# A change to a kernel

A Trainium2 kernel in raw Bass. Each change is traced through the code before it is run; then its result is given, and at the end why.

## The inputs

From the reference program:

~~~python
D_MODEL = 1024
BATCH = 1
SEQ = 512
DEPTH = 1
PLE_DIM = 256
D_FF = 2816
POOL_WIDTH = 512
POOL_WINDOWS = (2, 4, 8, 16)
POOL_GROUPS = len(POOL_WINDOWS)
POOL_GROUP_DIM = POOL_WIDTH // POOL_GROUPS
HEAD_DIM = 64
N_Q_HEADS = 8
N_KV_HEADS = 2
Q_PER_KV = N_Q_HEADS // N_KV_HEADS
ATTN_WIDTH = N_Q_HEADS * HEAD_DIM
KV_WIDTH = N_KV_HEADS * HEAD_DIM
WINDOW = 128
BLOCK = 128
MIX_IN = POOL_WIDTH + ATTN_WIDTH + 2 * KV_WIDTH
MIX_OUT = POOL_WIDTH + ATTN_WIDTH
EPS = 1e-6
NEG_INF = -1e30
kernel_name = "hymba_pool_swa_sink_macaron_ple"
_drawn_inputs = setup_inputs
def setup_inputs(seed: int = 0) -> dict:
    key = jax.random.key(seed)
    ks = jax.random.split(key, 24)
    f32 = jnp.float32
    def w(k, shape, fan_in):
        return jax.random.normal(k, shape, f32) * (fan_in ** -0.5)
    def gain(k, shape):
        return 1.0 + 0.05 * jax.random.normal(k, shape, f32)
    L = DEPTH
    return {
        "x": jax.random.normal(ks[0], (BATCH, SEQ, D_MODEL), f32),
        "p": jax.random.normal(ks[1], (DEPTH, BATCH, SEQ, PLE_DIM), f32),
        "ffn1_norm": gain(ks[2], (L, D_MODEL)),
        "ffn1_w_gate": w(ks[3], (L, D_MODEL, D_FF), D_MODEL),
        "ffn1_w_up": w(ks[4], (L, D_MODEL, D_FF), D_MODEL),
        "ffn1_w_down": w(ks[5], (L, D_FF, D_MODEL), D_FF),
        "mix_norm": gain(ks[6], (L, D_MODEL)),
        "w_in": w(ks[7], (L, D_MODEL, MIX_IN), D_MODEL),
        "pool_w": w(ks[8], (L, POOL_GROUPS, POOL_GROUP_DIM, POOL_GROUP_DIM), POOL_GROUP_DIM),
        "pool_scale": gain(ks[9], (L, POOL_WIDTH)),
        "q_norm": gain(ks[10], (L, HEAD_DIM)),
        "k_norm": gain(ks[11], (L, HEAD_DIM)),
        "attn_sinks": jax.random.normal(ks[12], (L, N_Q_HEADS), f32),
        "pool_out_norm": gain(ks[13], (L, POOL_WIDTH)),
        "attn_out_norm": gain(ks[14], (L, ATTN_WIDTH)),
        "w_out": w(ks[15], (L, MIX_OUT, D_MODEL), MIX_OUT),
        "ffn2_norm": gain(ks[16], (L, D_MODEL)),
        "ffn2_w_gate": w(ks[17], (L, D_MODEL, D_FF), D_MODEL),
        "ffn2_w_up": w(ks[18], (L, D_MODEL, D_FF), D_MODEL),
        "ffn2_w_down": w(ks[19], (L, D_FF, D_MODEL), D_FF),
        "ple_norm": gain(ks[20], (L, D_MODEL)),
        "w_ple_gate": w(ks[21], (L, D_MODEL, D_MODEL), D_MODEL),
        "w_ple_proj": w(ks[22], (L, PLE_DIM, D_MODEL), PLE_DIM),
    }
def setup_inputs(seed=0):
    import zlib
    import numpy as np
    out = dict(_drawn_inputs(seed))
    spreads = {}
    factors = {'attn_sinks': 6.033, 'ffn2_norm': 4.132, 'ple_norm': 8.0}
    for name, (base, spread) in spreads.items():
        noise = np.random.default_rng([zlib.crc32(name.encode()), seed]).standard_normal(out[name].shape)
        drawn = base * np.exp(spread * noise) if base else spread * noise
        out[name] = __import__('jax').numpy.asarray(drawn.astype(out[name].dtype))
    for name, factor in factors.items():
        out[name] = (out[name] * factor).astype(out[name].dtype)
    return out
~~~

## The kernel

This version passes the check below. Parts that the changes do not touch are left out, as marked.

~~~python
from contextlib import ExitStack
import concourse.bass as bass
from concourse import mybir
F32 = mybir.dt.float32
F32R = mybir.dt.float32r
ALU = mybir.AluOpType
ACT = mybir.ActivationFunctionType
P = 128
EPS = 1e-6
NEG = -1e30
POOL_WINDOWS = (2, 4, 8, 16)
SLOTS = 4
CHUNK = 1024
def layer(nc, x, p, ffn1_norm, ffn1_w_gate, ffn1_w_up, ffn1_w_down, mix_norm, w_in, pool_w, pool_scale,
          q_norm, k_norm, attn_sinks, pool_out_norm, attn_out_norm, w_out, ffn2_norm, ffn2_w_gate,
          ffn2_w_up, ffn2_w_down, ple_norm, w_ple_gate, w_ple_proj, out):
    _, S, D = x.shape
    FF = ffn1_w_gate.shape[2]
    HD = q_norm.shape[1]
    NQ = attn_sinks.shape[1]
    KD = D // P
    NB = S // P
    NF = FF // P
    G = len(POOL_WINDOWS)
    QP = NQ // 2
    PAD = max(POOL_WINDOWS)
    HALF = KD // 2
    GAINS = 4 * KD + 2 * G + QP + 2
    GU = 2 * NF
    DH = NF // 2
    FFN = GU + 2 * DH
    FFN1 = 0
    MIX = FFN1 + FFN
    C_K, C_Q, C_V, C_Q3 = MIX, MIX + 1, MIX + 4, MIX + 5
    C_U = MIX + 6
    C_POOLW = C_U + G
    C_WP = C_POOLW + 1
    C_WA = C_WP + HALF
    FFN2 = C_WA + HALF
    PROJ = FFN2 + FFN
    PLE = PROJ + 2
    CHUNKS = PLE + KD
    TWO_PART = {C_Q, C_Q + 1, C_Q + 2, C_Q3} | {C_WA + i for i in range(HALF)}
    QUADS = NF // 2
    def loads_of(slot, c0, quad=0):
        extra = sum(1 for c in TWO_PART if c <= c0 and c % SLOTS == slot)
        return 16 * (c0 // SLOTS + 1 + extra) + 16 * quad
    es = ExitStack()
    with es:
        def sb(name, shape, dt=F32, stack=es):
            return stack.enter_context(nc.sbuf_tensor(name, shape, dt))
        def sem(name):
            return es.enter_context(nc.semaphore(name))
# ... lines 54 to 67 left out
        mask = sb("mask", [P, 2, P])
        inv_count = sb("inv_count", [P, PAD])
        gain = sb("gain", [P, GAINS])
        gain_qk = sb("gain_qk", [P, 1])
# ... lines 72 to 83 left out
        with ExitStack() as phase:
# ... lines 85 to 89 left out
            v_lo = sb("v_lo", [P, NB, P], F32R, stack=phase)
            head_rstd = sb("head_rstd", [P, 2, S], stack=phase)
            win = sb("win", [P, 4, PAD + S], stack=phase)
            d_hi = sb("d_hi", [P, G, S], F32R, stack=phase)
            d_lo = sb("d_lo", [P, G, S], F32R, stack=phase)
            probs = sb("probs", [P, 2, NQ, 2 * P], stack=phase)
            pr_hi = sb("pr_hi", [P, 4, S], F32R, stack=phase)
            pr_lo = sb("pr_lo", [P, 4, S], F32R, stack=phase)
        with ExitStack() as phase:
            proj = sb("proj", [P, NB, D], stack=phase)
            gate = sb("gate", [P, NB, P * HALF], stack=phase)
            rstd_nat = sb("rstd_nat", [P, NB], stack=phase)
        probs_flat = probs[:].rearrange("p a n k -> p (a n k)")
        qk = [probs_flat[:, i * S:(i + 1) * S] for i in range(1 + QP)]
        qk_sq = [probs_flat[:, (5 + i) * S:(6 + i) * S] for i in range(3)]
        bank = [es.enter_context(nc.psum_tensor(f"bank{i}", [P, S], F32)) for i in range(8)]
        x_loaded = [sem(f"x_loaded{i}") for i in range(4)]
        p_loaded, gains_loaded, sinks_loaded = sem("p_loaded"), sem("gains_loaded"), sem("sinks_loaded")
        raw_loaded = [sem(f"raw_loaded{i}") for i in range(SLOTS)]
        w_hi_done, w_ready, w_used = sem("w_hi_done"), sem("w_ready"), sem("w_used")
        pool_consts, ident_ready, dve_consts = sem("pool_consts"), sem("ident_ready"), sem("dve_consts")
        gain1_loaded, gain_turned, gain1_ready, gain_ready = (
            sem("gain1_loaded"), sem("gain_turned"), sem("gain1_ready"), sem("gain_ready"))
        x_turned = sem("x_turned")
        p_turned, p_hi_done, p_ready = sem("p_turned"), sem("p_hi_done"), sem("p_ready")
        x_ready, h_hi_done, h_ready = sem("x_ready"), sem("h_hi_done"), sem("h_ready")
        sq_done, sumsq_added, stat_done, ln_done, rstd_ready = (
            sem("sq_done"), sem("sumsq_added"), sem("stat_done"), sem("ln_done"), sem("rstd_ready"))
        gate_scaled, silu_done, act_made, act_hi_done, act_ready = (
            sem("gate_scaled"), sem("silu_done"), sem("act_made"), sem("act_hi_done"), sem("act_ready"))
        down_done = sem("down_done")
        qk_scaled, qk_sq_done, head_ms_done, head_ln_done, head_rstd_ready = (
            sem("qk_scaled"), sem("qk_sq_done"), sem("head_ms_done"), sem("head_ln_done"), sem("head_rstd_ready"))
        qk_normed, qk_hi_done, qk_ready, kz_zeroed = (
            sem("qk_normed"), sem("qk_hi_done"), sem("qk_ready"), sem("kz_zeroed"))
        v_scaled, v_turned, v_hi_done, v_ready = sem("v_scaled"), sem("v_turned"), sem("v_hi_done"), sem("v_ready")
        u_scaled, win_step, win_summed = sem("u_scaled"), sem("win_step"), sem("win_summed")
        d_made, d_hi_done, d_ready = sem("d_made"), sem("d_hi_done"), sem("d_ready")
        pool_done, pool_hi_done, pool_sq_done, pool_ready, pool_summed = (
            sem("pool_done"), sem("pool_hi_done"), sem("pool_sq_done"), sem("pool_ready"), sem("pool_summed"))
        pool_stat, pool_ln, pool_rstd = sem("pool_stat"), sem("pool_ln"), sem("pool_rstd")
        s_done, s_taken, max_ready, exp_done, p_normed = (
            sem("s_done"), sem("s_taken"), sem("max_ready"), sem("exp_done"), sem("p_normed"))
        pr_turned, pr_hi_done, pr_ready = sem("pr_turned"), sem("pr_hi_done"), sem("pr_ready")
        pv_done, y_made, y_hi_done, y_sq_done, y_ready, y_folded, y_summed = (
            sem("pv_done"), sem("y_made"), sem("y_hi_done"), sem("y_sq_done"), sem("y_ready"), sem("y_folded"),
            sem("y_summed"))
        y_stat, y_ln, y_rstd = sem("y_stat"), sem("y_ln"), sem("y_rstd")
        wp_even, wp_added, wa_even = sem("wp_even"), sem("wp_added"), sem("wa_even")
        proj_kept = sem("proj_kept")
        ple_stat, ple_ln, ple_rstd = sem("ple_stat"), sem("ple_ln"), sem("ple_rstd")
        x_back, gate_tok, gate_ready, out_ready, out_stored = (
            sem("x_back"), sem("gate_tok"), sem("gate_ready"), sem("out_ready"), sem("out_stored"))
        dve_chain = sem("dve_chain")
        block = es.enter_context(nc.Block())
        def f32(ap):
            return ap.bitcast(F32)
        def halves(n):
            return ([4, 5, 6, 7], [0, 1, 2, 3]) if n == 0 else ([0, 1, 2, 3], [4, 5, 6, 7])
        def down_steps(eng, first, step):
            step(0, first % SLOTS, None)
            loops = (DH - 3) // SLOTS
            with eng.Fori(0, loops) as quad:
                for j in range(SLOTS):
                    step(1 + j, (first + 1 + j) % SLOTS, quad)
            for ch in range(1 + SLOTS * loops, DH):
                step(ch, (first + ch) % SLOTS, None)
        @block.sync
        def _(sp):
            def put(c, slot, parts, quad=None):
                if quad is not None:
                    sp.wait_ge(w_ready, (quad - 1) * SLOTS + c + 1)
                elif c >= SLOTS:
                    sp.wait_ge(w_ready, c - SLOTS + 1)
                for dst, src in parts:
                    sp.dma_start(dst, src).then_inc(raw_loaded[slot], 16)
            def ring(slot, cols, a):
                return raw[:, slot, 0:cols].rearrange("p (k c) -> p k c", k=a)
            def gate_up(c, w, f, quad=None):
                slot = c % SLOTS
                put(c, slot, [(ring(slot, CHUNK, KD),
                               w[0].rearrange("(k p) c -> p k c", p=P)[:, :, bass.ts(f, P)])], quad)
            def load_ffn(c0, w_gate, w_up, w_down, first_quad):
# ... lines 173 to 179 left out
                for half in range(2):
                    first = c0 + GU + half * DH
                    def step(ch, slot, quad):
                        q = 0 if quad is None else quad
                        put(first + ch, slot, [(ring(slot, CHUNK, 2),
                                                wd[:, bass.ds((q * SLOTS + ch) * 2, 2),
                                                   half * HALF * P:(half + 1) * HALF * P])], q)
                    down_steps(sp, first, step)
            x_v = x[0].rearrange("(b p) c -> p b c", p=P)
            W = D // 4
            def load_x(i):
                sp.dma_start(x_nat[:, :, i * W:(i + 1) * W], x_v[:, :, i * W:(i + 1) * W]).then_inc(x_loaded[i], 16)
# ... lines 192 to 218 left out
            def load_in(c, col):
                put(c, c % SLOTS, [(ring(c % SLOTS, CHUNK, KD), w_in_v[:, :, col:col + P])])
            def load_q(c, t):
                put(c, c % SLOTS, [(ring(c % SLOTS, CHUNK, KD)[:, :, g * HD:(g + 1) * HD],
                                    w_in_v[:, :, o_q + (g * QP + t) * HD:o_q + (g * QP + t + 1) * HD])
                                   for g in range(2)])
# ... lines 225 to 229 left out
            for g in reversed(range(G)):
                load_in(C_U + G - 1 - g, g * P)
            put(C_POOLW, C_POOLW % SLOTS, [(ring(C_POOLW % SLOTS, G * P, G), pool_w[0].rearrange("g c d -> c g d"))])
            for i in range(HALF):
                c = C_WP + i
# ... lines 235 to 246 left out
                                    [:, :, half * S:(half + 1) * S])])
            for half in range(2):
                for i in range(HALF):
                    c = PLE + half * HALF + i
                    put(c, c % SLOTS, [(ring(c % SLOTS, CHUNK, 2), w_ple_gate[0].rearrange("(k p) c -> p k c", p=P)
                                        [:, 2 * i:2 * i + 2, half * S:(half + 1) * S])])
            for half in range(2):
                for b in range(NB):
                    sp.wait_ge(out_ready, half * NB + b + 1)
                    sp.dma_start(out[0, b * P:(b + 1) * P, half * S:(half + 1) * S],
                                 proj[:, b, half * S:(half + 1) * S]).then_inc(out_stored, 16)
            sp.wait_ge(out_stored, 16 * 2 * NB)
        @block.gpsimd
        def _(pool):
            pool.memset(ident[:], 0.0).then_inc(pool_consts, 1)
            pool.wait_ge(pool_consts, 1)
            pool.affine_select(out=ident[:], in_=ident[:], compare_op=ALU.not_equal, fill=1.0, base=0,
                               pattern=[[-1, P]], channel_multiplier=1).then_inc(ident_ready, 1)
            def lo_of(slot, count):
                pool.wait_ge(w_hi_done, count)
                pool.tensor_tensor(w_lo[:, slot, :], raw[:, slot, :], f32(w_hi[:, slot, :]),
                                   ALU.subtract).then_inc(w_ready, 1)
            for c in range(SLOTS):
                lo_of(c, c + 1)
            pool.memset(mask[:], 0.0).then_inc(pool_consts, 1)
            pool.wait_ge(pool_consts, 2)
            pool.affine_select(out=mask[:, 0, :], in_=mask[:, 0, :], compare_op=ALU.is_gt, fill=NEG, base=0,
                               pattern=[[1, P]], channel_multiplier=-1).then_inc(pool_consts, 1)
            pool.affine_select(out=mask[:, 1, :], in_=mask[:, 1, :], compare_op=ALU.is_ge, fill=NEG, base=0,
                               pattern=[[-1, P]], channel_multiplier=1).then_inc(pool_consts, 1)
            with pool.Fori(1, C_POOLW // SLOTS) as quad:
                for slot in range(SLOTS):
                    lo_of(slot, quad * SLOTS + slot + 1)
            steps = 0
            for i in range(G):
                w = POOL_WINDOWS[G - 1 - i]
                pool.wait_ge(u_scaled, i + 1)
                if i:
                    pool.wait_ge(d_made, i)
                width, src = 1, win[:, i % 2, :]
                while width < w:
                    dst = win[:, 2 + (width.bit_length() - 1) % 2, :]
                    ins = pool.tensor_tensor(dst[:, PAD:], src[:, PAD:], src[:, PAD - width:PAD + S - width], ALU.add)
                    width, src = 2 * width, dst
                    if width < w:
                        steps += 1
                        ins.then_inc(win_step, 1)
                        pool.wait_ge(win_step, steps)
                ins.then_inc(win_summed, 1)
                lo_of(i, C_POOLW + i + 1)
            def pool_sum(i):
                pool.wait_ge(pool_sq_done, i + 1)
                if i > 1:
                    pool.wait_ge(pool_summed, i - 1)
                pool.tensor_tensor(sumsq[:], sumsq[:], rstd[:], ALU.add).then_inc(pool_summed, 1)
            def y_sum(b):
                pool.wait_ge(y_sq_done, 2 * b + 2)
                pool.tensor_tensor(tmp[:, 2, 0:2 * P], tmp[:, 2, 0:2 * P], tmp[:, 2, 2 * P:], ALU.add)\
                    .then_inc(y_folded, 1)
                pool.wait_ge(y_folded, b + 1)
                pool.tensor_tensor(tmp[:, 3, b * P:(b + 1) * P], tmp[:, 2, 0:P], tmp[:, 2, P:2 * P], ALU.add)\
                    .then_inc(y_summed, 1)
            y_sum(0)
            pool_sum(1)
            y_sum(1)
            pool_sum(2)
            pool_sum(3)
            lo_of(0, C_WP + HALF)
            y_sum(2)
            lo_of(1, C_WA + 1)
            lo_of(2, C_WA + 2)
            y_sum(3)
            lo_of(3, C_WA + 3)
            with pool.Fori(C_WA // SLOTS + 1, CHUNKS // SLOTS) as quad:
                for slot in range(SLOTS):
                    lo_of(slot, quad * SLOTS + slot + 1)
            for c in range(CHUNKS // SLOTS * SLOTS, CHUNKS):
                lo_of(c % SLOTS, c + 1)
        @block.scalar
        def _(act):
            def split(c, slot=None, quad=0):
                slot = c % SLOTS if slot is None else slot
                act.wait_ge(raw_loaded[slot], loads_of(slot, c, quad))
                if c >= SLOTS:
                    act.wait_ge(w_used, c - SLOTS + 1 + SLOTS * quad)
                nc.scalar.activation(w_hi[:, slot, :], raw[:, slot, :], ACT.Copy).then_inc(w_hi_done, 1)
            def h_round(ph, d):
                act.wait_ge(x_ready, ph * KD + d + 1)
                if ph == 2 and d == HALF:
                    act.wait_ge(w_used, C_WA + HALF)
                if ph == 2 and d == 0:
                    act.wait_ge(w_used, C_WP + HALF)
                nc.scalar.activation(h_hi[:, d, :], x_t[:, d, :], ACT.Copy,
                                     scale=gain[:, ph * KD + d:ph * KD + d + 1]).then_inc(h_hi_done, 1)
            def h_square(ph, d):
                act.wait_ge(x_ready, ph * KD + d + 1)
                if d == 0:
                    if ph == 2:
                        act.wait_ge(pool_stat, 1)
                    nc.scalar.activation(sumsq[:], x_t[:, 0, :], ACT.Square).then_inc(sq_done, 1)
                    return
                if d >= 3:
                    act.wait_ge(sumsq_added, ph * (KD - 1) + d - 2)
                nc.scalar.activation(tmp[:, 2 + d % 2, :], x_t[:, d, :], ACT.Square).then_inc(sq_done, 1)
            def rsqrt(dst, src, n, ln_sem, ln_count, out_sem):
                nc.scalar.activation(dst, src, ACT.Ln, scale=1.0 / n, bias=eps[:, 0:1]).then_inc(ln_sem, 1)
                act.wait_ge(ln_sem, ln_count)
                nc.scalar.activation(dst, dst, ACT.Exp, scale=-0.5).then_inc(out_sem, 1)
            def rstd_of(ph, b):
                act.wait_ge(stat_done, ph + 1)
                rsqrt(rstd[:], bank[b][:], D, ln_done, ph + 1, rstd_ready)
            def swiglu(n, f, quad=0):
                count = n * NF + f + 1 + 2 * quad
                act.wait_ge(gate_scaled, count)
                nc.scalar.activation(tmp[:, 2 * (f % 2), :], tmp[:, 2 * (f % 2), :], ACT.Silu).then_inc(silu_done, 1)
                act.wait_ge(act_made, count)
                nc.scalar.activation(act_hi[:, f + 2 * quad, :], tmp[:, 2 * (f % 2) + 1, :],
                                     ACT.Copy).then_inc(act_hi_done, 1)
            def ffn_scalar(n, c0):
# ... lines 366 to 377 left out
                for half in range(2):
                    first = c0 + GU + SLOTS + half * DH
                    if half == 0:
                        down_steps(act, first, lambda ch, slot, quad: split(
                            first + ch, slot, 0 if quad is None else quad))
                        for d in range(HALF):
                            h_round(n * 2 + 1, d)
                            h_square(n * 2 + 1, d)
                    elif n == 0:
                        for ch in range(DH):
                            split(first + ch)
                    else:
                        down_steps(act, first, lambda ch, slot, quad: split(
                            first + ch, slot, 0 if quad is None else quad))
                for d in range(HALF, KD):
                    h_round(n * 2 + 1, d)
# ... lines 394 to 424 left out
            def qk_square(i):
                act.wait_ge(qk_scaled, i + 1)
                if i >= 3:
                    act.wait_ge(head_ms_done, i - 2)
                nc.scalar.activation(qk_sq[i % 3], qk[i], ACT.Square).then_inc(qk_sq_done, 1)
            def head_rsqrt(i):
                act.wait_ge(head_ms_done, i + 1)
                if i >= 2:
                    act.wait_ge(qk_normed, i - 1)
                rsqrt(head_rstd[:, i % 2, :], bank[(0, 3)[i % 2]][:], HD, head_ln_done, i + 1, head_rstd_ready)
            def qk_round(i):
                act.wait_ge(qk_normed, i + 1)
                if i == 0:
                    act.wait_ge(kz_zeroed, 4)
                    for g in range(2):
                        rows = slice(g * HD, (g + 1) * HD)
                        nc.scalar.activation(kz_hi[rows, g, :], qk[0][rows], ACT.Copy).then_inc(qk_hi_done, 1)
                else:
                    nc.scalar.activation(q_hi[:, i - 1, :], qk[i], ACT.Copy).then_inc(qk_hi_done, 1)
            def d_round(i):
                act.wait_ge(d_made, i + 1)
                nc.scalar.activation(d_hi[:, i, :], head_rstd[:, 1, :], ACT.Copy).then_inc(d_hi_done, 1)
            def softmax(b):
                act.wait_ge(max_ready, b + 1)
                nc.scalar.activation(small[:, b % 2, 3, :], small[:, b % 2, 2, :], ACT.Exp).then_inc(exp_done, 1)
                lo = P if b == 0 else 0
                for n in range(NQ):
                    nc.scalar.activation(probs[:, b % 2, n, lo:], probs[:, b % 2, n, lo:], ACT.Exp,
                                         bias=small[:, b % 2, 1, n:n + 1],
                                         accum_out=small[:, b % 2, 4, n:n + 1]).then_inc(exp_done, 1)
            def pr_round(b):
                for i, slot in enumerate((1, 3) if b == 0 else range(4)):
                    act.wait_ge(pr_turned, (0 if b == 0 else 4 * b - 2) + i + 1)
                    nc.scalar.activation(pr_hi[:, slot, :], bank[slot][:], ACT.Copy).then_inc(pr_hi_done, 1)
            def y_square(b):
                for g in range(2):
                    rows = slice(g * HD, (g + 1) * HD)
                    act.wait_ge(y_made, 2 * b + g + 1)
                    if b:
                        act.wait_ge(y_summed, b)
                    nc.scalar.activation(tmp[rows, 2, :], bank[4 + g][rows], ACT.Square).then_inc(y_sq_done, 1)
            def y_round(b):
                act.wait_ge(y_made, 2 * b + 2)
                if b == 0:
                    act.wait_ge(w_used, C_U + G)
                nc.scalar.activation(h_hi[:, G:, b * P:(b + 1) * P], tmp[:, 1, :].rearrange("p (t q) -> p t q", t=QP),
                                     ACT.Copy).then_inc(y_hi_done, 1)
            def pool_round(i):
# ... lines 473 to 475 left out
                else:
                    act.wait_ge(w_used, C_POOLW + 1)
                src = bank[6 + i % 2][:]
                nc.scalar.activation(h_hi[:, g, :], src, ACT.Copy, scale=gain_pool[:, g:g + 1]).then_inc(pool_hi_done, 1)
                if i == 0:
                    act.wait_ge(u_scaled, G)
                if i > 1:
                    act.wait_ge(pool_summed, i - 1)
                nc.scalar.activation(sumsq[:] if i == 0 else rstd[:], src, ACT.Square,
                                     scale=gain[:, 4 * KD + g:4 * KD + g + 1]).then_inc(pool_sq_done, 1)
            qk_square(0)
# ... lines 487 to 505 left out
            nc.scalar.activation(v_hi[:].rearrange("p b c -> p (b c)"), bank[1][:], ACT.Copy).then_inc(v_hi_done, 1)
            split(C_POOLW)
            softmax(0)
            split(C_WP)
# ... lines 510 to 529 left out
            act.wait_ge(pool_stat, 1)
            rsqrt(head_rstd[:, 0, :], bank[6][:], G * P, pool_ln, 1, pool_rstd)
            split(C_WP + 3)
            y_square(2)
# ... lines 534 to 541 left out
            act.wait_ge(y_stat, 1)
            rsqrt(head_rstd[:, 1, :], bank[7][:], NQ * HD, y_ln, 1, y_rstd)
            split(FFN2)
            for d in range(HALF):
# ... lines 546 to 583 left out
        def _(dve):
            chained = [0]
            def link(ins):
                chained[0] += 1
                ins.then_inc(dve_chain, 1)
                dve.wait_ge(dve_chain, chained[0])
            def h_rest(ph, d):
                dve.wait_ge(h_hi_done, ph * KD + d + 1)
                nc.vector.scalar_tensor_tensor(h_lo[:, d, :], x_t[:, d, :], gain[:, ph * KD + d:ph * KD + d + 1],
                                               f32(h_hi[:, d, :]), ALU.mult, ALU.subtract).then_inc(h_ready, 1)
            def h_add(ph, d):
                if d == 0:
                    return
                dve.wait_ge(sq_done, ph * KD + d + 1)
                if d > 1:
                    dve.wait_ge(sumsq_added, ph * (KD - 1) + d - 1)
                nc.vector.tensor_tensor(sumsq[:], sumsq[:], tmp[:, 2 + d % 2, :], ALU.add).then_inc(sumsq_added, 1)
            def ffn_vector(n, c0):
                dve.wait_ge(rstd_ready, 2 * n + 1)
                dve.wait_ge(sumsq_added, (2 * n + 1) * (KD - 1))
                def tile(f, quad=0, first=False):
                    count = n * NF + f + 1 + 2 * quad
                    a = tmp[:, 2 * (f % 2), :]
                    t = tmp[:, 2 * (f % 2) + 1, :]
                    gb, ub = (bank[4 * n + 2 * (f % 2) + i] for i in range(2))
                    dve.wait_ge(w_used, c0 + 2 * f + 1 + SLOTS * quad)
                    if not first:
                        dve.wait_ge(act_ready, count - 2)
                    nc.vector.tensor_tensor(a, gb[:], rstd[:], ALU.mult).then_inc(gate_scaled, 1)
                    dve.wait_ge(w_used, c0 + 2 * f + 2 + SLOTS * quad)
                    dve.wait_ge(silu_done, count)
                    nc.vector.tensor_tensor(t, ub[:], a, ALU.mult).then_inc(act_made, 1)
                    dve.wait_ge(act_hi_done, count)
                    nc.vector.tensor_tensor(act_lo[:, f + 2 * quad, :], t, f32(act_hi[:, f + 2 * quad, :]),
                                            ALU.subtract).then_inc(act_ready, 1)
                tile(0, first=True)
                tile(1, first=True)
                with dve.Fori(1, QUADS) as quad:
                    tile(0, quad)
                    tile(1, quad)
                ph = 2 * n + 1
                for half, banks in enumerate(halves(n)):
                    last = c0 + GU + (half + 1) * DH
                    for i in range(HALF):
# ... lines 628 to 632 left out
                        if half == 0 and i == 0:
                            dve.wait_ge(act_ready, (n + 1) * NF)
                        link(nc.vector.scalar_tensor_tensor(tmp[:, i % 2, :], bank[banks[i]][:], 0.5, rstd[:],
                                                            ALU.mult, ALU.mult))
                        nc.vector.tensor_tensor(x_t[:, d, :], x_t[:, d, :], tmp[:, i % 2, :], ALU.add)\
                            .then_inc(x_ready, 1)
                        dve.wait_ge(x_ready, (2 * n + 1) * KD + d + 1)
# ... lines 640 to 646 left out
            nc.vector.memset(eps[:], EPS).then_inc(dve_consts, 1)
            link(nc.vector.memset(head_ones[:], 0.0))
            for g in range(2):
                nc.vector.memset(head_ones[g * HD:(g + 1) * HD, g * HD:(g + 1) * HD], 1.0).then_inc(dve_consts, 1)
            for i in range(PAD):
                nc.vector.memset(inv_count[:, i:i + 1], 1.0 / (i + 1)).then_inc(dve_consts, 1)
            dve.wait_ge(dve_consts, 4 + PAD)
            def later_gains():
                dve.wait_ge(gain_turned, 2)
                link(nc.vector.tensor_copy(gain[:, KD:], bank[7][:, KD:GAINS]))
                nc.vector.scalar_tensor_tensor(gain_qk[:], gain[:, GAINS - 2:GAINS - 1], HD ** -0.5, gain[:, GAINS - 1:GAINS], ALU.mult, ALU.mult)\
                    .then_inc(gain_ready, 1)
                nc.vector.tensor_tensor(gain_pool[:], gain[:, 4 * KD:4 * KD + G], gain[:, 4 * KD + G:4 * KD + 2 * G],
                                        ALU.mult).then_inc(gain_ready, 1)
                dve.wait_ge(sinks_loaded, 16)
                nc.vector.tensor_copy(sink[:].rearrange("p (t g) -> p g t", g=2),
                                      sink_in[:].rearrange("p (g t) -> p g t", g=2)).then_inc(gain_ready, 1)
# ... lines 664 to 682 left out
            for k in range(2):
                dve.wait_ge(p_hi_done, k + 1)
                nc.vector.tensor_tensor(pt_lo[:, k, :], bank[5 + k][:], f32(pt_hi[:, k, :]), ALU.subtract)\
                    .then_inc(p_ready, 1)
            ffn_vector(0, FFN1)
            dve.wait_ge(w_used, MIX)
            for t in (kz_hi, kz_lo):
                nc.vector.memset(f32(t[0:HD, 1, :]), 0.0).then_inc(kz_zeroed, 1)
                nc.vector.memset(f32(t[HD:P, 0, :]), 0.0).then_inc(kz_zeroed, 1)
            link(nc.vector.memset(win[:, :, 0:PAD], 0.0))
            dve.wait_ge(rstd_ready, 2)
            def qk_scale(i):
                if i < 4:
                    dve.wait_ge(w_used, C_K + i + 1)
                    src = bank[4 + i]
                else:
                    dve.wait_ge(w_used, C_Q3 + 1)
                    src = bank[2]
                nc.vector.tensor_tensor(qk[i], src[:], rstd[:], ALU.mult).then_inc(qk_scaled, 1)
            def qk_norm(i):
                dve.wait_ge(head_rstd_ready, i + 1)
                dve.wait_ge(qk_scaled, i + 1)
                r = head_rstd[:, i % 2, :]
                if i == 0:
                    nc.vector.scalar_tensor_tensor(qk[0], qk[0], gain_qk[:, 0:1], r, ALU.mult, ALU.mult)\
                        .then_inc(qk_normed, 1)
                    dve.wait_ge(qk_hi_done, 2)
                    dve.wait_ge(kz_zeroed, 4)
                    for g in range(2):
                        rows = slice(g * HD, (g + 1) * HD)
                        nc.vector.tensor_tensor(kz_lo[rows, g, :], qk[0][rows], f32(kz_hi[rows, g, :]), ALU.subtract)\
                            .then_inc(qk_ready, 1)
                else:
                    nc.vector.tensor_tensor(qk[i], qk[i], r, ALU.mult).then_inc(qk_normed, 1)
                    dve.wait_ge(qk_hi_done, 2 + i)
                    nc.vector.tensor_tensor(q_lo[:, i - 1, :], qk[i], f32(q_hi[:, i - 1, :]), ALU.subtract)\
                        .then_inc(qk_ready, 1)
            def u_scale(i):
                dve.wait_ge(w_used, C_U + i + 1)
                if i > 1:
                    dve.wait_ge(d_made, i - 1)
                nc.vector.tensor_tensor(win[:, i % 2, PAD:], bank[4 + i][:], rstd[:], ALU.mult).then_inc(u_scaled, 1)
            def d_make(i):
                w = POOL_WINDOWS[G - 1 - i]
                u, total = win[:, i % 2, :], win[:, 2 + (w.bit_length() - 2) % 2, :]
                dve.wait_ge(win_summed, i + 1)
                d = head_rstd[:, 1, :]
                if i:
                    dve.wait_ge(d_ready, i)
                link(nc.vector.scalar_tensor_tensor(d, total[:, PAD:], 1.0 / w, u[:, PAD:], ALU.mult, ALU.subtract))
                head = total[:, PAD:PAD + w]
                link(nc.vector.tensor_tensor(head, head, inv_count[:, 0:w], ALU.mult))
                nc.vector.tensor_tensor(d[:, 0:w], head, u[:, PAD:PAD + w], ALU.subtract).then_inc(d_made, 1)
            def d_rest(i):
                dve.wait_ge(d_hi_done, i + 1)
                dve.wait_ge(d_made, i + 1)
                nc.vector.tensor_tensor(d_lo[:, i, :], head_rstd[:, 1, :], f32(d_hi[:, i, :]), ALU.subtract)\
                    .then_inc(d_ready, 1)
            def row_max(b):
                if b == 0:
                    dve.wait_ge(qk_ready, 6)
                elif b > 1:
                    dve.wait_ge(p_normed, b - 1)
                sm = small[:, b % 2]
                lo = P if b == 0 else 0
                for n in range(NQ):
                    if n % 2 == 0:
                        dve.wait_ge(s_done, QP * b + n // 2 + 1)
                    nc.vector.tensor_tensor_reduce(
                        out=probs[:, b % 2, n, lo:], in0=bank[n // 2][:, (n % 2) * 2 * P + lo:(n % 2 + 1) * 2 * P],
                        in1=mask[:].rearrange("p a k -> p (a k)")[:, lo:], scale=1.0, scalar=-3.0e38,
                        op0=ALU.add, op1=ALU.max, accum_out=sm[:, 0, n:n + 1]).then_inc(s_taken, 1)
                dve.wait_ge(s_taken, NQ * (b + 1))
                link(nc.vector.tensor_tensor(sm[:, 5, :], sm[:, 0, :], sink[:], ALU.max))
                link(nc.vector.tensor_scalar(sm[:, 1, :], sm[:, 5, :], -1.0, None, ALU.mult))
                nc.vector.tensor_tensor(sm[:, 2, :], sink[:], sm[:, 5, :], ALU.subtract).then_inc(max_ready, 1)
            def normalise(b):
                lo = P if b == 0 else 0
                dve.wait_ge(exp_done, (NQ + 1) * (b + 1))
                sm = small[:, b % 2]
                link(nc.vector.tensor_tensor(sm[:, 6, :], sm[:, 4, :], sm[:, 3, :], ALU.add))
                link(nc.vector.reciprocal(sm[:, 7, :], sm[:, 6, :]))
                pb = probs[:, b % 2, :, lo:]
                nc.vector.tensor_tensor(pb, pb, sm[:, 7, :].unsqueeze(2).broadcast_to([P, NQ, 2 * P - lo]),
                                        ALU.mult).then_inc(p_normed, 1)
            def pr_rest(b):
                base = 0 if b == 0 else 4 * b - 2
                for i, slot in enumerate((1, 3) if b == 0 else range(4)):
                    dve.wait_ge(pr_hi_done, base + i + 1)
                    nc.vector.tensor_tensor(pr_lo[:, slot, :], bank[slot][:], f32(pr_hi[:, slot, :]), ALU.subtract)\
                        .then_inc(pr_ready, 1)
            def y_gain(b):
                if b:
                    dve.wait_ge(y_ready, b)
                for g in range(2):
                    rows = slice(g * HD, (g + 1) * HD)
                    dve.wait_ge(pv_done, 2 * b + g + 1)
                    nc.vector.tensor_tensor(
                        tmp[rows, 1, :].rearrange("p (t q) -> p t q", t=QP),
                        bank[4 + g][rows].rearrange("p (t q) -> p t q", t=QP),
                        gain[rows, 5 * KD:5 * KD + QP].unsqueeze(2).broadcast_to([HD, QP, P]), ALU.mult)\
                        .then_inc(y_made, 1)
            def y_rest(b):
                dve.wait_ge(y_hi_done, b + 1)
                dve.wait_ge(y_made, 2 * b + 2)
                nc.vector.tensor_tensor(h_lo[:, G:, b * P:(b + 1) * P], tmp[:, 1, :].rearrange("p (t q) -> p t q", t=QP),
                                        f32(h_hi[:, G:, b * P:(b + 1) * P]), ALU.subtract).then_inc(y_ready, 1)
            def wp_add(d):
                if d % 2 == 0:
                    dve.wait_ge(wp_even, d // 2 + 1)
                else:
                    dve.wait_ge(w_used, C_WP + d // 2 + 1)
                dve.wait_ge(pool_rstd, 1)
                if d:
                    dve.wait_ge(wp_added, d)
                link(nc.vector.tensor_tensor(tmp[:, 0, :], bank[6 + (d + 1) % 2][:], head_rstd[:, 0, :], ALU.mult))
                nc.vector.tensor_tensor(x_t[:, d, :], x_t[:, d, :], tmp[:, 0, :], ALU.add).then_inc(wp_added, 1)
            def pool_rest(i):
                g = G - 1 - i
                dve.wait_ge(pool_sq_done, i + 1)
                nc.vector.scalar_tensor_tensor(h_lo[:, g, :], bank[6 + i % 2][:], gain_pool[:, g:g + 1],
                                               f32(h_hi[:, g, :]), ALU.mult, ALU.subtract).then_inc(pool_ready, 1)
            for i in range(4):
                qk_scale(i)
            qk_norm(0)
            dve.wait_ge(w_used, C_V + 1)
            nc.vector.tensor_tensor(tmp[:, 0, :], bank[1][:], rstd[:], ALU.mult).then_inc(v_scaled, 1)
            qk_norm(1)
            qk_norm(2)
            qk_scale(4)
            qk_norm(3)
            qk_norm(4)
            dve.wait_ge(v_hi_done, 1)
            nc.vector.tensor_tensor(v_lo[:].rearrange("p b c -> p (b c)"), bank[1][:],
                                    f32(v_hi[:].rearrange("p b c -> p (b c)")), ALU.subtract).then_inc(v_ready, 1)
            u_scale(0)
            row_max(0)
            u_scale(1)
            row_max(1)
            normalise(0)
            d_make(0)
            pr_rest(0)
            u_scale(2)
            d_rest(0)
            normalise(1)
            d_make(1)
            row_max(2)
            d_rest(1)
            y_gain(0)
            pr_rest(1)
            d_make(2)
            u_scale(3)
            normalise(2)
            d_rest(2)
            d_make(3)
            pool_rest(0)
            row_max(3)
            d_rest(3)
            y_rest(0)
            y_gain(1)
            pool_rest(1)
            pr_rest(2)
            pool_rest(2)
            pool_rest(3)
            y_rest(1)
            normalise(3)
            y_gain(2)
            wp_add(0)
            wp_add(1)
            y_rest(2)
            pr_rest(3)
            wp_add(2)
            y_gain(3)
            wp_add(3)
            y_rest(3)
            wp_add(4)
            wp_add(5)
            wp_add(6)
            wp_add(7)
            for d in range(KD):
                if d % 2 == 0:
                    dve.wait_ge(wa_even, d // 2 + 1)
                else:
                    dve.wait_ge(w_used, C_WA + d // 2 + 1)
                dve.wait_ge(y_rstd, 1)
                dve.wait_ge(wp_added, KD)
                link(nc.vector.tensor_tensor(tmp[:, d % 2, :], bank[d % 4][:], head_rstd[:, 1, :], ALU.mult))
                nc.vector.tensor_tensor(x_t[:, d, :], x_t[:, d, :], tmp[:, d % 2, :], ALU.add).then_inc(x_ready, 1)
                dve.wait_ge(x_ready, 2 * KD + d + 1)
                if 1 <= d <= HALF:
                    h_rest(2, d - 1)
# ... lines 874 to 879 left out
            for half in range(2):
                for b in range(NB):
                    dve.wait_ge(gate_ready, half * NB + b + 1)
                    dve.wait_ge(proj_kept, 2 * NB)
                    o = proj[:, b, half * S:(half + 1) * S]
                    link(nc.vector.tensor_tensor(o, o, gate[:, b, :], ALU.mult))
                    dve.wait_ge(x_back, half * NB + b + 1)
                    nc.vector.tensor_tensor(o, o, bank[4 + b][:], ALU.add).then_inc(out_ready, 1)
        @block.tensor
        def _(pe):
            def product(dst, a_hi, a_lo, b_hi, b_lo, first, last):
                nc.tensor.matmul(dst, a_hi, b_hi, start=first, stop=False)
                nc.tensor.matmul(dst, a_hi, b_lo, start=False, stop=False)
                return nc.tensor.matmul(dst, a_lo, b_hi, start=False, stop=last)
            def from_chunk(dst, slot, col, b_hi, b_lo, first, last):
                return product(dst, w_hi[:, slot, col:col + P], w_lo[:, slot, col:col + P], b_hi, b_lo, first, last)
            def from_h(dst, slot, k_from, k_to):
                for k in range(k_from, k_to):
                    ins = from_chunk(dst, slot, k * P, h_hi[:, k, :], h_lo[:, k, :], k == 0, k == KD - 1)
                return ins
            def turn(dst, src, rows=P):
                return nc.tensor.transpose(dst, src, ident[0:rows, 0:rows])
            def stat(ph, b):
                pe.wait_ge(sumsq_added, (ph + 1) * (KD - 1))
                nc.tensor.matmul(bank[b][:], ones[:], sumsq[:], start=True, stop=True).then_inc(stat_done, 1)
# ... lines 905 to 918 left out
            def ffn_tensor(n, c0):
# ... lines 920 to 926 left out
                for half, banks in enumerate(halves(n)):
                    first = c0 + GU + half * DH
                    if half == 0:
                        pe.wait_ge(act_ready, (n + 1) * NF - 2)
# ... lines 931 to 934 left out
                    else:
                        pe.wait_ge(act_made, (n + 1) * NF)
                    def step(ch, slot, quad):
                        q = 0 if quad is None else quad
                        pe.wait_ge(w_ready, q * SLOTS + first + ch + 1)
                        if ch == DH - 1:
                            pe.wait_ge(act_ready, (n + 1) * NF)
                        last = ch == DH - 1
                        order = [(kk, i) for kk in range(2) for i in range(HALF)]
                        if last:
                            order = [(kk, i) for i in range(HALF) for kk in range(2)]
                        for kk, i in order:
                            k = q * 2 * SLOTS + 2 * ch + kk
                            ins = from_chunk(bank[banks[i]][:], slot, (kk * HALF + i) * P, act_hi[:, k, :],
                                             act_lo[:, k, :], ch == 0 and kk == 0, last and kk == 1)
                            if last and kk == 1 and i < HALF - 1:
                                ins.then_inc(down_done, 1)
                        ins.then_inc(w_used, 1)
                    down_steps(pe, first, step)
            pe.wait_ge(ident_ready, 1)
            def turn_x(d):
                if d % 2 == 0:
                    pe.wait_ge(x_loaded[d // 2], 16)
                if d == 3:
                    pe.wait_ge(gain1_ready, 1)
                if d >= 4:
                    pe.wait_ge(x_ready, d - 3)
                for b in range(NB):
                    ins = turn(bank[4 + d % 4][:, b * P:(b + 1) * P], x_nat[:, b, d * P:(d + 1) * P])
                ins.then_inc(x_turned, 1)
# ... lines 965 to 989 left out
            for j in range(2, SLOTS):
                pe.wait_ge(w_ready, j + 1)
                from_h(bank[j][:], j, 0, HALF)
                if j == 2:
                    pe.wait_ge(dve_consts, 4 + PAD)
                    stat(0, 4)
                from_h(bank[j][:], j, HALF, KD).then_inc(w_used, 1)
# ... lines 997 to 999 left out
            def in_chunk(c, b):
                pe.wait_ge(w_ready, c + 1)
                from_h(bank[b][:], c % SLOTS, 0, KD).then_inc(w_used, 1)
            def half_chunk(c, b, half):
                pe.wait_ge(w_ready, c + 1)
                ins = from_h(bank[b][:], c % SLOTS, half * HALF, (half + 1) * HALF)
                if half:
                    ins.then_inc(w_used, 1)
            def head_ms(i):
                pe.wait_ge(qk_sq_done, i + 1)
                if i >= 2:
                    pe.wait_ge(head_ln_done, i - 1)
                else:
                    pe.wait_ge(rstd_ready, 2)
                nc.tensor.matmul(bank[(0, 3)[i % 2]][:], head_ones[:], qk_sq[i % 3], start=True, stop=True)\
                    .then_inc(head_ms_done, 1)
            def scores(b):
# ... lines 1017 to 1020 left out
                for t in range(QP):
                    if b:
                        pe.wait_ge(s_taken, NQ * (b - 1) + 2 * t + 2)
                        if b > 1:
                            pe.wait_ge(pr_ready, 4 * (b - 1) - 2)
                    lo, width = (P, P) if b == 0 else (0, 2 * P)
                    key = max(b - 1, 0) * P
                    q = slice(b * P, (b + 1) * P)
                    dst = bank[t][:].rearrange("p (g k) -> p g k", g=2)[:, :, lo:]
                    product(dst, q_hi[:, t, q], q_lo[:, t, q], kz_hi[:, :, key:key + width],
                            kz_lo[:, :, key:key + width], True, True).then_inc(s_done, 1)
            def turn_probs(b):
                pe.wait_ge(p_normed, b + 1)
                pe.wait_ge(s_taken, NQ * min(b + 2, NB))
                for g in range(2):
                    for kb in range(1 if b == 0 else 0, 2):
                        for t in range(QP):
                            ins = turn(bank[2 * g + kb][:, t * P:(t + 1) * P],
                                       probs[:, b % 2, 2 * t + g, kb * P:(kb + 1) * P])
                        ins.then_inc(pr_turned, 1)
            def values(b):
# ... lines 1042 to 1044 left out
                else:
                    pe.wait_ge(u_scaled, 2)
                base = 0 if b == 0 else 4 * b - 2
                kbs = range(1 if b == 0 else 0, 2)
# ... lines 1049 to 1067 left out
            def pool_map(i):
                pe.wait_ge(w_ready, C_POOLW + 1)
                pe.wait_ge(d_ready, i + 1)
                if i < 2:
                    pe.wait_ge(u_scaled, 3 + i)
                else:
                    pe.wait_ge(pool_ready, i - 1)
                from_chunk(bank[6 + i % 2][:], C_POOLW % SLOTS, (G - 1 - i) * P, d_hi[:, i, :], d_lo[:, i, :],
                           True, True).then_inc(pool_done if i < G - 1 else w_used, 1)
            head_ms(0)
# ... lines 1078 to 1176 left out
            def x_to_tokens(half):
                for b in range(NB):
                    if half:
                        pe.wait_ge(out_ready, b + 1)
                    for d in range(HALF):
                        ins = turn(bank[4 + b][:, d * P:(d + 1) * P], x_t[:, half * HALF + d, b * P:(b + 1) * P])
                    ins.then_inc(x_back, 1)
# ... lines 1184 to 1199 left out
_INPUTS = ["x", "p", "ffn1_norm", "ffn1_w_gate", "ffn1_w_up", "ffn1_w_down", "mix_norm", "w_in", "pool_w",
           "pool_scale", "q_norm", "k_norm", "attn_sinks", "pool_out_norm", "attn_out_norm", "w_out", "ffn2_norm",
           "ffn2_w_gate", "ffn2_w_up", "ffn2_w_down", "ple_norm", "w_ple_gate", "w_ple_proj"]
def kernel(**inputs):
# ... lines 1204 to 1208 left out
    for name in _INPUTS:
        a = np.ascontiguousarray(inputs[name])
        arrays["in_" + name] = a
        args.append(nc.dram_tensor("in_" + name, a.shape, mybir.dt.from_np(a.dtype), kind="ExternalInput").ap())
    shape = arrays["in_x"].shape
    args.append(nc.dram_tensor("out_x", shape, F32, kind="ExternalOutput").ap())
# ... lines 1215 to 1218 left out
~~~

## The check

Each version is built for the chip and then run in the instruction-level simulator with its race detector on. The run must end, and the outputs must be finite and agree with the reference within bounds. A version can fail by a data race, a semaphore race, a deadlock, NaN or inf, wrong values, a read of memory that it has not written, or a refusal by the build. The simulator fills memory that was never written with NaN and refuses most reads of bytes that still belong to an earlier tile.

## Change 1, to the kernel above

~~~diff
--- before.py
+++ after.py
@@ -123,7 +123,7 @@
         qk_normed, qk_hi_done, qk_ready, kz_zeroed = (
             sem("qk_normed"), sem("qk_hi_done"), sem("qk_ready"), sem("kz_zeroed"))
         v_scaled, v_turned, v_hi_done, v_ready = sem("v_scaled"), sem("v_turned"), sem("v_hi_done"), sem("v_ready")
-        u_scaled, win_step, win_summed = sem("u_scaled"), sem("win_step"), sem("win_summed")
+        u_scaled, win_step = sem("u_scaled"), sem("win_step")
         d_made, d_hi_done, d_ready = sem("d_made"), sem("d_hi_done"), sem("d_ready")
         pool_done, pool_hi_done, pool_sq_done, pool_ready, pool_summed = (
             sem("pool_done"), sem("pool_hi_done"), sem("pool_sq_done"), sem("pool_ready"), sem("pool_summed"))
@@ -277,23 +277,37 @@
             with pool.Fori(1, C_POOLW // SLOTS) as quad:
                 for slot in range(SLOTS):
                     lo_of(slot, quad * SLOTS + slot + 1)
-            steps = 0
-            for i in range(G):
+            steps = [0]
+            def step(ins):
+                steps[0] += 1
+                ins.then_inc(win_step, 1)
+                pool.wait_ge(win_step, steps[0])
+            def d_make(i):
                 w = POOL_WINDOWS[G - 1 - i]
+                u = win[:, i % 2, :]
                 pool.wait_ge(u_scaled, i + 1)
-                if i:
-                    pool.wait_ge(d_made, i)
-                width, src = 1, win[:, i % 2, :]
+                width, total = 1, u
                 while width < w:
                     dst = win[:, 2 + (width.bit_length() - 1) % 2, :]
-                    ins = pool.tensor_tensor(dst[:, PAD:], src[:, PAD:], src[:, PAD - width:PAD + S - width], ALU.add)
-                    width, src = 2 * width, dst
-                    if width < w:
-                        steps += 1
-                        ins.then_inc(win_step, 1)
-                        pool.wait_ge(win_step, steps)
-                ins.then_inc(win_summed, 1)
-                lo_of(i, C_POOLW + i + 1)
+                    step(pool.tensor_tensor(dst[:, PAD:], total[:, PAD:], total[:, PAD - width:PAD + S - width], ALU.add))
+                    width, total = 2 * width, dst
+                d = head_rstd[:, 1, :]
+                pool.tensor_tensor(d[:, 0:w], total[:, PAD:PAD + w], inv_count[:, 0:w], ALU.mult).then_inc(win_step, 1)
+                steps[0] += 1
+                step(pool.tensor_scalar(d[:, w:], total[:, PAD + w:], 1.0 / w, None, ALU.mult))
+                pool.tensor_tensor(d, d, u[:, PAD:], ALU.subtract).then_inc(d_made, 1)
+            def d_rest(i):
+                pool.wait_ge(d_hi_done, i + 1)
+                pool.wait_ge(d_made, i + 1)
+                pool.tensor_tensor(d_lo[:, i, :], head_rstd[:, 1, :], f32(d_hi[:, i, :]), ALU.subtract)\
+                    .then_inc(d_ready, 1)
+            for i in range(G):
+                d_make(i)
+                if i < G - 1:
+                    lo_of(i, C_POOLW + i + 1)
+                d_rest(i)
+                pool.wait_ge(d_ready, i + 1)
+            lo_of(G - 1, C_POOLW + G)
             def pool_sum(i):
                 pool.wait_ge(pool_sq_done, i + 1)
                 if i > 1:
@@ -722,22 +736,6 @@
                 if i > 1:
                     dve.wait_ge(d_made, i - 1)
                 nc.vector.tensor_tensor(win[:, i % 2, PAD:], bank[4 + i][:], rstd[:], ALU.mult).then_inc(u_scaled, 1)
-            def d_make(i):
-                w = POOL_WINDOWS[G - 1 - i]
-                u, total = win[:, i % 2, :], win[:, 2 + (w.bit_length() - 2) % 2, :]
-                dve.wait_ge(win_summed, i + 1)
-                d = head_rstd[:, 1, :]
-                if i:
-                    dve.wait_ge(d_ready, i)
-                link(nc.vector.scalar_tensor_tensor(d, total[:, PAD:], 1.0 / w, u[:, PAD:], ALU.mult, ALU.subtract))
-                head = total[:, PAD:PAD + w]
-                link(nc.vector.tensor_tensor(head, head, inv_count[:, 0:w], ALU.mult))
-                nc.vector.tensor_tensor(d[:, 0:w], head, u[:, PAD:PAD + w], ALU.subtract).then_inc(d_made, 1)
-            def d_rest(i):
-                dve.wait_ge(d_hi_done, i + 1)
-                dve.wait_ge(d_made, i + 1)
-                nc.vector.tensor_tensor(d_lo[:, i, :], head_rstd[:, 1, :], f32(d_hi[:, i, :]), ALU.subtract)\
-                    .then_inc(d_ready, 1)
             def row_max(b):
                 if b == 0:
                     dve.wait_ge(qk_ready, 6)
@@ -820,24 +818,16 @@
             u_scale(1)
             row_max(1)
             normalise(0)
-            d_make(0)
             pr_rest(0)
             u_scale(2)
-            d_rest(0)
             normalise(1)
-            d_make(1)
             row_max(2)
-            d_rest(1)
             y_gain(0)
             pr_rest(1)
-            d_make(2)
             u_scale(3)
             normalise(2)
-            d_rest(2)
-            d_make(3)
             pool_rest(0)
             row_max(3)
-            d_rest(3)
             y_rest(0)
             y_gain(1)
             pool_rest(1)
~~~

### Trace

1. Hunks in order.
 - Semaphores: `win_summed` is dropped; `u_scaled` and `win_step` remain.
 - Pool: the window loop becomes `d_make(i)` and `d_rest(i)` on GpSimd. They touch `win`, `inv_count`, `head_rstd[:, 1, :]`, `d_hi`, `d_lo`, `u_scaled`, `win_step`, `d_made`, `d_hi_done` and `d_ready`. `lo_of(i, ...)` moves between them for i<3 and after `d_rest(3)` for i=3.
 - Vector: the definitions of `d_make` and `d_rest` go.
 - Vector: their eight calls go from the sequence.

2. Numbers. NF=22, DH=11, FFN=66, MIX=66, C_U=72, C_POOLW=76, C_WP=77, C_WA=81, G=4, PAD=16, S=512. Windows for i=0..3 are 16, 8, 4, 2. The Pool `lo_of` calls cover chunks 76, 77, 78, 79 on slots 0..3, with counts 77..80, as before; then `lo_of(0, C_WP + HALF)` is count 81. No chunk is lost, and the order of `w_ready` is unchanged.

3. Values for i=0, w=16. Width 1: dst `win[:, 2]`; 2: `win[:, 3]`; 4: `win[:, 2]`; 8: `win[:, 3]`, so total is slot 3. For w=2 a single trip leaves total in slot 2. No dst equals its source. `d[:, 0:w]` is total times `inv_count` (1/(t+1)), `d[:, w:]` is total/w from column PAD+w, 512-w columns each side, and the subtraction takes `u[:, PAD:]`, 512 columns. That is the old result without overwriting the head of total. The arithmetic agrees.

4. Same-engine order on Pool: is each read after its write? Each sum passes through `step`, which waits on `win_step` at the running total. The head product increments `win_step` without its own wait; the next `step` waits for a total that includes both. For i=0: 4 sums give 4, the head makes 5, the scaling 6, with a wait at 6. The two writes are to disjoint columns. The in-place subtraction follows that wait and increments `d_made`; `d_rest` waits `d_made` i+1. For i=3 there is one sum, then 2 more, and the same wait on the total. Totals are 6, 11, 15, 18. All increments of `win_step` come from Pool and each wait needs every one so far, so no alternative increment can meet it.

5. Overwrites between trips. `d_make(i+1)` writes `win[:, 2]`, for w=8 and w=4 also `win[:, 3]`, and `head_rstd[:, 1, :]`. Pool's earlier reads of them are closed by `pool.wait_ge(d_ready, i + 1)`, and the ScalarE read in `d_round` by `pool.wait_ge(d_hi_done, i + 1)`. The DVE refills `win[:, i % 2]` in `u_scale(2)` and `u_scale(3)` after `dve.wait_ge(d_made, i - 1)`, that is 1 and 2, which now signal the completed subtraction, the last read of u.

6. First write to `head_rstd[:, 1, :]` by Pool: does anything still read it? `qk_norm(1)` and `qk_norm(3)` did, on the DVE. Formerly the writer was the DVE itself. Now `pool.wait_ge(u_scaled, 1)` must cover it. `qk_norm(3)` increments `qk_normed`, `qk_round(3)` waits for 4, and the DVE waits `qk_hi_done` 5 before going on to `u_scale(0)`. The read is therefore complete, and the ScalarE writes behind `head_rstd_ready` too.

7. `inv_count` and the pads of `win` have a new or moved reader. The DVE writes `inv_count` and then runs `dve.wait_ge(dve_consts, 4 + PAD)`; the pad memset is in `link`, which waits. Both precede `u_scaled` 1, which Pool awaits. No unwritten or unordered read.

8. Later overwrite of `head_rstd[:, 1, :]` by the `y_rstd` rsqrt. It waits `y_stat`. The PE's `pool_map(3)` waits `d_ready` 4, and its `w_used` 77 gates `split(C_WP + 3)` (chunk 80, needs w_used 77), printed before that rsqrt on ScalarE. Pool's last read is complete by then. Memory of `win` or `d_lo` reused by a later phase is behind the same `d_ready` 4, since `C_WP` and later chunks follow `pool_map(3)` in the `w_used` count.

9. Operands. All Pool operands are SBUF: `win`, `head_rstd`, `d_hi`, `d_lo`, `inv_count`. The Trainium skill's page on PSUM forbids GpSimd any PSUM operand; none is used. The F32R destination `d_lo` matches in kind the matmul operand `w_lo` that Pool already produces. `tensor_scalar` has fp32 data and one immediate.
 All are elementwise on identical partitions, so the GPSIMD page's warning on stale bytes written by a different core does not apply, and waits stand there anyway.

10. Deadlock: Pool is now held in `d_rest(i)` for ScalarE's `d_round(i)`. The ScalarE calls in lines 510 to 529 are left out, so constraints that the old code forced are used.
 - i=0: `lo_of(0, 77)` needs `split(C_POOLW)`, printed before `softmax(0)`; it needs w_used 73, a u chunk. `d_round(0)` needs `d_made` 1, already given.
 - i=1: `lo_of(1, 78)` needs `split(C_WP)`, printed right after `softmax(0)`.
 - i=2: `lo_of(2, 79)` precedes `d_rest(2)`. Could `split(78)` stand on ScalarE after something needing `d_ready` 3? Those include `pool_round(2)` and `d_round(3)`. In the old code `d_made` 4 needed the last window sum, which stood behind `lo_of(2)`; and `pool_map(2)` needs `pool_ready` 1 from `pool_rest(0)`, which stood after the old `d_make(3)`. The passing order thus must have `split(78)` before both. No cycle.

11. i=3: `lo_of(3, 80)` now follows `d_rest(3)`. Chunk 79 is used by the PE only after `pool_map(3)`, so nothing needed for `d_ready` 4 waits on it. Standing after `d_rest(3)`, it puts no need for `split(79)` on `d_ready` 4, but it now waits for `d_round(3)` itself.

12. `y_sum(0)` now also stands behind `d_rest(3)`. Does `y_square(1)`, waiting `y_summed` 1, precede `d_round(3)` on ScalarE? The old DVE ran `d_rest(3)`, then `y_rest(0)`, then `y_gain(1)`, and `y_square(1)` waits `y_made` 3. So `d_round(3)` was necessarily ahead. `pool_sum(1)` serves `pool_round(2)`'s successors, likewise behind `d_ready` 3: `pool_sum(1)` needs only `pool_sq_done` 2, and is awaited by `pool_round(2)`; if that preceded `d_round(3)` the old code would have needed `pool_map(2)`, possible in principle before `d_round(3)`. Correction in the next step.

13. `pool_round(2)` waits `pool_summed` 1, which Pool gives after `y_sum(0)`, now after `d_rest(3)`. Could ScalarE run `pool_round(2)` ahead of `d_round(3)`? `pool_rest(1)` stands on the old DVE after `d_rest(3)`; `pool_map(2)` needs only `pool_ready` 1. But `y_sum(0)` also follows `lo_of(3, 80)`. `y_sum(0)` itself does not force `d_round(3)`, so the old waits alone leave this order open. The forms seen, `d_round` being needed in the DVE sequence well before `pool_rest(1)`, make it unlikely; the deciding lines are left out.

14. DVE with the blocks removed. `row_max(2)` keeps `p_normed` 1 and `s_done`; `pool_rest(0)` keeps `pool_sq_done` 1; `pr_rest(2)` still follows `y_gain(1)`'s `pv_done`. `u_scale(3)` waits `d_made` 2, reachable once Pool passes `d_rest(0)`. The `link` count adjusts itself at build. No wait on the vanished `win_summed` is left in the printed lines.

15. Weighing. No printed line gives a race, an unwritten read or a wrong value. The riskiest new access is Pool's first write to `head_rstd[:, 1, :]`, closed by `u_scaled` 1 behind `qk_hi_done` 5. The residual risk is a wait cycle through the ScalarE order left out. The forecast is a pass.

Verdict before the run: it passes the check (chance of passing: 86 in 100).

### Result

The version passed the check.

## Why change 1 passed

A near version was refused by the build:

~~~text
ValueError: I-583: Engine Pool is invalid for TensorScalarPtr instruction. Must be DVE. A scalar_tensor_tensor runs only on the Vector engine (DVE), and the compiler refuses the program. Use nc.vector.scalar_tensor_tensor
  line 1205, in kernel: layer(nc, *args)
  line 259, in layer: @block.gpsimd
  line 305, in _: d_make(i)
  line 296, in d_make: step(pool.scalar_tensor_tensor(d, total[:, PAD:], 1.0 / w, u[:, PAD:], ALU.mult, ALU.subtract))
~~~

From that version to this one:

~~~diff
--- before.py
+++ after.py
@@ -292,9 +292,9 @@
                     step(pool.tensor_tensor(dst[:, PAD:], total[:, PAD:], total[:, PAD - width:PAD + S - width], ALU.add))
                     width, total = 2 * width, dst
-                first = total[:, PAD:PAD + w]
                 d = head_rstd[:, 1, :]
-                step(pool.scalar_tensor_tensor(d, total[:, PAD:], 1.0 / w, u[:, PAD:], ALU.mult, ALU.subtract))
-                step(pool.tensor_tensor(first, first, inv_count[:, 0:w], ALU.mult))
-                pool.tensor_tensor(d[:, 0:w], first, u[:, PAD:PAD + w], ALU.subtract).then_inc(d_made, 1)
+                pool.tensor_tensor(d[:, 0:w], total[:, PAD:PAD + w], inv_count[:, 0:w], ALU.mult).then_inc(win_step, 1)
+                steps[0] += 1
+                step(pool.tensor_scalar(d[:, w:], total[:, PAD + w:], 1.0 / w, None, ALU.mult))
+                pool.tensor_tensor(d, d, u[:, PAD:], ALU.subtract).then_inc(d_made, 1)
             def d_rest(i):
                 pool.wait_ge(d_hi_done, i + 1)
~~~

The easiest place to break was the engine itself: the window mean moves from the Vector engine to GpSimd, and the old code formed it with one `scalar_tensor_tensor`. The near version kept that instruction as `step(pool.scalar_tensor_tensor(d, total[:, PAD:], 1.0 / w, u[:, PAD:], ALU.mult, ALU.subtract))`, and the build refused it: engine Pool is invalid for TensorScalarPtr, which must be DVE. The rule comes from the message.

This version splits the operation into `step(pool.tensor_scalar(d[:, w:], total[:, PAD + w:], 1.0 / w, None, ALU.mult))` and `pool.tensor_tensor(d, d, u[:, PAD:], ALU.subtract).then_inc(d_made, 1)`, which the build accepts on Pool. The head columns come from a separate `tensor_tensor` with `inv_count`, so columns 0 to w-1 and w to 511 are each written once before the subtraction.

Ordering holds because that head product adds to `win_step`, `steps[0] += 1` counts it, and the next `step` waits for a total containing both writes. Reuse of `win[:, 2]` and `head_rstd[:, 1, :]` is held by `pool.wait_ge(d_ready, i + 1)` and `pool.wait_ge(d_hi_done, i + 1)`. The operands are all in SBUF, as the Trainium skill's PSUM page requires of GpSimd.

On a chip. No chip run of this version is shown, and a pass in the simulator leaves that open.

The trace in hindsight. The forecast was right. Steps 4, 5 and 9 carry it: the counted `win_step` totals 6, 11, 15 and 18 recount correctly, the reuse waits close, and the operands are in SBUF. Step 9 did not establish which instruction forms Pool accepts; the accepted build settles that.

Step 12 is right that `d_round(3)` was necessarily ahead of `y_square(1)`: `y_made` 3 comes from `y_gain(1)`, which the old DVE ran after `d_rest(3)`. It is false in saying that `pool_sum(1)` serves the successors of `pool_round(2)` and is likewise safe: `pool_round(2)` itself waits on `pool_summed` 1, and the old waits do not put it after `d_round(3)`. The end of the step and step 13 correct this.

Steps 10 to 13 rest on ScalarE and PE lines left out; the run shows no cycle there. Step 8's order through `split(C_WP + 3)` uses printed lines and the `w_used` wait in `split`.

To carry over. When elementwise work moves from the Vector engine to GpSimd, check each instruction form as well as its memory: `scalar_tensor_tensor` is refused on Pool, while `tensor_scalar` with an immediate and `tensor_tensor` were accepted here. Then recount the chain semaphore for any increment that has no wait of its own.
